# A change to a kernel

A Trainium2 kernel in raw Bass. Each change is traced through the code before it is run; then its result is given, and at the end why.

## The inputs

From the reference program:

~~~python
D_MODEL = 1024
BATCH = 1
SEQ = 1024
DEPTH = 2
DEC_BATCH = 8
DEC_SEQ = 8
PAST_LEN = 1024
PAGE_SIZE = 128
N_A_LAYERS = DEPTH // 2
N_B_LAYERS = DEPTH - N_A_LAYERS
N_HEADS = 16
HEAD_DIM = D_MODEL // N_HEADS
CONV_WIDTH = 3
D_FF = -(-8 * D_MODEL // (3 * 256)) * 256
PLE_DIM = 256
Q_BLOCK = 128
EPS = 1e-6
FORGET_BIAS_INIT = 3.0
kernel_name = "yoco_shortconv_forgetting_attn_step"
_drawn_inputs = setup_inputs
def setup_inputs(seed: int = 0) -> dict:
    key = jax.random.key(seed)
    ks = jax.random.split(key, 28)
    n_pages = PAST_LEN // PAGE_SIZE
    n_used = DEC_BATCH * n_pages
    n_pool = n_used + n_used // 4
    def nrm(k, shape, scale):
        return jax.random.normal(k, shape, jnp.float32) * scale
    return {
        'x_prompt': nrm(ks[0], (BATCH, SEQ, D_MODEL), 1.0),
        'x_sample': nrm(ks[1], (DEC_BATCH, DEC_SEQ, D_MODEL), 1.0),
        'state_conv': nrm(ks[2], (N_A_LAYERS, DEC_BATCH, CONV_WIDTH - 1, D_MODEL), 1.0),
        'cache_k': nrm(ks[3], (n_pool, PAGE_SIZE, N_HEADS, HEAD_DIM), 1.0),
        'cache_v': nrm(ks[4], (n_pool, PAGE_SIZE, N_HEADS, HEAD_DIM), 1.0),
        'cache_logf': jax.nn.log_sigmoid(FORGET_BIAS_INIT + nrm(ks[5], (n_pool, PAGE_SIZE, N_HEADS), 1.0)),
        'page_table': jax.random.permutation(ks[6], n_pool)[:n_used].reshape(DEC_BATCH, n_pages).astype(jnp.int32),
        'p_prompt': nrm(ks[7], (DEPTH, BATCH, SEQ, PLE_DIM), 1.0),
        'p_sample': nrm(ks[8], (DEPTH, DEC_BATCH, DEC_SEQ, PLE_DIM), 1.0),
        'norm_g': 1.0 + nrm(ks[9], (DEPTH, 4, D_MODEL), 0.02),
        'w_in': nrm(ks[10], (N_A_LAYERS, D_MODEL, 3 * D_MODEL), D_MODEL ** -0.5),
        'w_conv': nrm(ks[11], (N_A_LAYERS, CONV_WIDTH, D_MODEL), CONV_WIDTH ** -0.5),
        'w_out': nrm(ks[12], (N_A_LAYERS, D_MODEL, D_MODEL), D_MODEL ** -0.5),
        'g_kv': 1.0 + nrm(ks[13], (D_MODEL,), 0.02),
        'w_k': nrm(ks[14], (D_MODEL, D_MODEL), D_MODEL ** -0.5),
        'w_v': nrm(ks[15], (D_MODEL, D_MODEL), D_MODEL ** -0.5),
        'w_f': nrm(ks[16], (D_MODEL, N_HEADS), D_MODEL ** -0.5),
        'b_f': FORGET_BIAS_INIT + nrm(ks[17], (N_HEADS,), 0.1),
        'w_q': nrm(ks[18], (N_B_LAYERS, D_MODEL, D_MODEL), D_MODEL ** -0.5),
        'w_o': nrm(ks[19], (N_B_LAYERS, D_MODEL, D_MODEL), D_MODEL ** -0.5),
        'w_gate': nrm(ks[20], (DEPTH, D_MODEL, D_FF), D_MODEL ** -0.5),
        'w_up': nrm(ks[21], (DEPTH, D_MODEL, D_FF), D_MODEL ** -0.5),
        'w_down': nrm(ks[22], (DEPTH, D_FF, D_MODEL), D_FF ** -0.5),
        'w_ple': nrm(ks[23], (DEPTH, PLE_DIM, D_MODEL), PLE_DIM ** -0.5),
        'w_ple_gate': nrm(ks[24], (DEPTH, D_MODEL, D_MODEL), D_MODEL ** -0.5),
    }
def setup_inputs(seed=0):
    import zlib
    import numpy as np
    out = dict(_drawn_inputs(seed))
    spreads = {}
    factors = {'g_kv': 2.74}
    for name, (base, spread) in spreads.items():
        noise = np.random.default_rng([zlib.crc32(name.encode()), seed]).standard_normal(out[name].shape)
        drawn = base * np.exp(spread * noise) if base else spread * noise
        out[name] = __import__('jax').numpy.asarray(drawn.astype(out[name].dtype))
    for name, factor in factors.items():
        out[name] = (out[name] * factor).astype(out[name].dtype)
    return out
~~~

## The kernel

This version passes the check below. Parts that the changes do not touch are left out, as marked.

~~~python
from contextlib import ExitStack
import concourse.bass as bass
from concourse import mybir
F32 = mybir.dt.float32
F32R = mybir.dt.float32r
I32 = mybir.dt.int32
ALU = mybir.AluOpType
ACT = mybir.ActivationFunctionType
AX_X = mybir.AxisListType.X
ds = bass.ds
P = 128
D = 1024
C = D // P
SEQ = 1024
NB, NQ = 8, 8
NS = NB * NQ
T = SEQ + NS
H, DH = 16, 64
D_FF = 2816
PLE = 256
PAGE, NPG, POOL = 128, 8, 80
# ... lines 22 to 26 left out
TOKB = [(128 * i, 128) for i in range(8)] + [(SEQ, NS)]
NTB = len(TOKB)
# ... lines 29 to 37 left out
RAWS = 3
HLS = 2
# ... lines 40 to 45 left out
ROW_G, ROW_KV, ROW_CONV, ROW_STATE, NVEC = 0, 8, 9, 12, 28
REG = C * T * 4
B0 = 16640
A_H, A_XH, A_XL, A_Y, A_G = (B0 + i * REG for i in range(5))
A_RAW = B0 + 5 * REG
A_WH = A_RAW + RAWS * 4096
A_STG = A_WH + HLS * 4096
A_RB = A_STG + 8192
A_MISC = A_RB + 4352
def trunk(nc, ins, outs):
# ... lines 56 to 59 left out
     v_sample, logf_sample) = outs
    kT_dram = nc.dram_tensor("kT_scratch", [D, T], F32).ap()
    fsum_dram = nc.dram_tensor("fsum_scratch", [2, H, SEQ], F32R).ap()
    def sb(name, shape, dt, off):
        return nc.alloc_sbuf_tensor_at(name, shape, dt, offset=off)
# ... lines 65 to 103 left out
    off = A_MISC
# ... lines 105 to 114 left out
    ident = misc("ident", [P, P])
# ... lines 116 to 126 left out
    causal_r = sb("causal_r", [P, P], F32R, off + 512)
    ident_r = sb("ident_r", [P, P], F32R, off + 1024)
# ... lines 129 to 134 left out
    segm = misc("segm", [H, NS])
    one16 = misc("one16", [H, 1])
    fsum_new = misc("fsum_new", [H, NS])
    conv_rows = sb("conv_rows", [2 + 2 * NB, D], F32, A_STG)
    fz = sb("fz", [H, T], F32, A_G + 6 * T * 4)
    flog = sb("flog", [H, T], F32, A_G + 7 * T * 4)
    raw_first = sb("raw_first", [P, SEQ], F32, A_XL + 4352)
    raw_next = sb("raw_next", [P, SEQ], F32, A_RAW)
    aug = sb("aug", [P, SEQ], F32, A_RB)
    k_hh = [sb(f"k_hh{i}", [P, SEQ], F32R, A_XH + 16384 * i) for i in range(2)]
    k_low = [sb(f"k_low{i}", [DH + 4, SEQ], F32R, A_XH + 16384 * i + 4096) for i in range(2)]
    q_hl = [sb(f"q_hl{i}", [P, SEQ], F32R, A_XH + 16384 * i + 8192) for i in range(2)]
    q_high = [sb(f"q_high{i}", [DH + 4, SEQ], F32R, A_XH + 16384 * i + 12288) for i in range(2)]
# ... lines 148 to 160 stand in the diff
    v_page = sb("v_page", [P, NPG, D], F32, A_Y)
    sprob = sb("sprob", [P, NK + NS], F32, A_XL)
# ... lines 163 to 177 stand in the diff
    qdiag = [sb(f"qdiag{i}", [P, C, QW], F32, A_STG + 512 + 1024 * i) for i in range(2)]
    SSUM = {"n_ffn0": ssum, "n_kv": ssum_kv, "n_ffn1": ssum}
    PSQ = {"n_ffn0": psq, "n_kv": psq_kv, "n_ffn1": psq}
    with ExitStack() as ctx:
        psum = ctx.enter_context(nc.psum_tensor("psum", [P, 8, 512], F32))
        def sem(name):
            return ctx.enter_context(nc.semaphore(name))
# ... lines 185 to 194 left out
        x_landed = [sem(f"x_landed{i}") for i in range(NTB)]
        vec_tr, vec_done = sem("vec_tr"), sem("vec_done")
        tr_ready = sem("tr_ready")
        tr_act, tr_dve = sem("tr_act"), sem("tr_dve")
# ... lines 199 to 240 left out
        head_landed = [sem(f"head_landed{i}") for i in range(2)]
        head_raw_landed = [sem(f"head_raw_landed{i}") for i in range(2)]
        aug_landed = [sem(f"aug_landed{i}") for i in range(2)]
        low_split = sem("low_split")
# ... lines 245 to 253 stand in the diff
        qbd_zero, qbd_ready = sem("qbd_zero"), sem("qbd_ready")
        kpage_used = sem("kpage_used")
        st_ready, st_act, st_dve = sem("st_ready"), sem("st_act"), sem("st_dve")
        cum_ready, fb_ready = sem("cum_ready"), sem("fb_ready")
        ss_ready, ss_max, ss_exp = sem("ss_ready"), sem("ss_max"), sem("ss_exp")
        sp_step = sem("sp_step")
        spv_done, so_rows = sem("spv_done"), sem("so_rows")
        so_tr, so_taken = sem("so_tr"), sem("so_taken")
        passed = sem("passed")
# ... lines 263 to 292 stand in the diff
        V0 = SLAB0["v"]
        V_END = NT * (BLK0["v"] + 6)
        def v_unit_ready(tb, half):
# ... lines 296 to 340 left out
        def _(sp):
            def cols(w, c0, n=P, k=C):
                return w[:, ds(c0, n)].rearrange("(k p) n -> p k n", p=P)
            def load(n, src, k, width, i=None, per=0):
                slot = n % RAWS
# ... lines 346 to 351 left out
                sp.dma_start(raw[slot][:, :].rearrange("p (k n) -> p k n", k=k), src)\
                    .then_inc(raw_landed[slot], 16)
# ... lines 354 to 390 left out
            def load_raw(g):
                hh, mm = g % 2, g // 2
                sp.dma_start(head_raw(g)[0:DH, :], kT_dram[DH * g:DH * g + DH, 0:SEQ]).then_inc(head_raw_landed[hh], 16)
                sp.dma_start(head_raw(g)[DH:P, :], qo[DH * hh:DH * hh + DH, mm, 0:SEQ]).then_inc(head_raw_landed[hh], 16)
# ... lines 395 to 425 left out
            sp.wait_ge(pv_done, NPAIRS)
            for pg in range(4, NPG):
                load_k(0, pg)
            with sp.Fori(1, NB) as b:
                for pg in range(NPG):
                    sp.wait_ge(kpage_used, b * NPG + (pg + 1 - NPG))
                    load_k(b, pg)
            sp.wait_ge(kpage_used, NB * NPG)
# ... lines 434 to 442 left out
        def _(pool):
# ... lines 444 to 446 left out
            for tb, (t0, n) in enumerate(TOKB):
# ... lines 448 to 456 left out
                if tb == 0:
                    pool.memset(ident[:, :], 0.0).then_inc(consts, 1)
# ... lines 459 to 489 left out
            def store_rows(tr0, prompt, sample):
                for tb, (t0, n) in enumerate(TOKB):
                    pool.wait_ge(tr_act, tr0 + tb + 1)
                    pool.wait_ge(tr_dve, tr0 + tb + 1)
# ... lines 494 to 501 left out
            pool.dma_start(logf_sample.rearrange("b t h -> (b t) h"), lf[P - NS:P, 8, :]).then_inc(f_stored, 16)
# ... lines 503 to 511 left out
            def load_head(g):
                hh, mm = g % 2, g // 2
                keys = kT_dram[DH * g:DH * g + DH, 0:SEQ]
                queries = qo[DH * hh:DH * hh + DH, mm, 0:SEQ]
                if g > 1:
                    pool.wait_ge(s_ready, NI * (g - 1))
                else:
                    pool.wait_ge(slab_used, v_slab_used(2 * C))
                for half in range(2):
                    pool.dma_start(k_hh[hh][DH * half:DH * half + DH, :], keys).then_inc(head_landed[hh], 16)
                if g == 0:
                    pool.wait_ge(slab_used, v_slab_used(2 * C + 2))
                for half in range(2):
                    pool.dma_start(q_hl[hh][DH * half:DH * half + DH, :], queries).then_inc(head_landed[hh], 16)
                if g == 0:
                    pool.wait_ge(slab_used, v_slab_used(V_FIRST_CHUNKS - 1))
                pool.dma_start(q_high[hh][0:DH, :], queries).then_inc(head_landed[hh], 16)
# ... lines 529 to 531 left out
            def low_parts(g):
                hh = g % 2
                pool.wait_ge(head_raw_landed[hh], 32 * (g // 2 + 1))
                pool.wait_ge(head_landed[hh], 80 * (g // 2 + 1))
# ... lines 536 to 541 left out
            def store_v(tb):
                t0, n = TOKB[tb]
                pool.wait_ge(tr_act, TR_V + tb + 1)
                pool.wait_ge(tr_dve, TR_V + tb + 1)
# ... lines 546 to 548 left out
                else:
                    pool.dma_start(v_sample.rearrange("b t h d -> (b t) (h d)"), rows_out[NTB % 2][0:n, :])\
                        .then_inc(rows_stored[NTB % 2], 16)
# ... lines 552 to 564 left out
            def load_v(b):
                for pg in range(NPG):
                    pool.wait_ge(spv_done, b * (NPG + 1) + (pg + 1))
# ... lines 568 to 573 left out
            pool.memset(nexpand[:, :], 0.0).then_inc(consts, 1)
            pool.memset(qsel[:, :], 0.0).then_inc(consts, 1)
            pool.memset(wmask[:, :], 0.0).then_inc(consts, 1)
            pool.wait_ge(consts, 9)
            mask(nexpand[:, :], [[1, H], [0, NQ]], 0, -1, ALU.not_equal, -1.0)
            mask(qsel[:, :], [[0, H], [1, NQ]], 0, -1, ALU.not_equal, 1.0)
            mask(wmask[:, :], [[1, 120]], -56, 0)
            pool.wait_ge(consts, 12)
            mask(wmask[:, :], [[-1, 120]], 56, 1)
            for r in range(2):
                pool.wait_ge(rows_stored[r], 16 * 5)
            for i in range(2):
# ... lines 586 to 592 stand in the diff
                load_head(g)
                load_rows(g)
                low_parts(g)
# ... lines 596 to 603 stand in the diff
            ffn(1)
            for m in range(C - 1):
                pool.wait_ge(y_rows, NT * (m + 1))
                pool.dma_start(y_rows_of(m, 0, 8), yrow[m % 2][:, 0:8, :]).then_inc(y_stored[m % 2], 16)
                pool.dma_start(y_sample_of(m), yrow[m % 2][P - NS:P, 8, :]).then_inc(y_stored[m % 2], 16)
            pool.wait_ge(y_rows, NT * C)
            pool.dma_start(y_sample_of(C - 1), yrow[(C - 1) % 2][P - NS:P, 8, :]).then_inc(last_sample_stored, 16)
# ... lines 611 to 619 left out
        def _(act_e):
            A = nc.scalar.activation
            def hi(n, gain=None, i=None, per=0, multiplied=None):
# ... lines 623 to 632 left out
                if gain is None:
                    A(out[:, :], src[:, :], ACT.Copy).then_inc(hi_ready, 1)
# ... lines 635 to 661 left out
            def joint(name, y_, squares, post_row, pre_row, ffn_slab):
# ... lines 663 to 684 left out
                def first_taken(u, t):
                    t0, n = TILES[t]
                    act_e.wait_ge(acc_ready, ready(b0 + 8, t, True, u))
                    A((act, up_raw)[u][:, t0:t0 + n], acc(u, t), ACT.Copy).then_inc(acc_free, 1)
# ... lines 689 to 736 left out
            def keep_row(q):
                t0, n = TILES[q % NT]
                act_e.wait_ge(row_ready, q + 1)
                A(rbB[:, t0:t0 + n], psum[:, 7, 0:n], ACT.Copy).then_inc(row_kept, 1)
            def take_in(tb):
                t0, n = TOKB[tb]
                act_e.wait_ge(tr_ready, 2 * (TR_X + tb) + 1)
                A(h[:, 0:4, t0:t0 + n], psum[:, X_BANK[tb], :].rearrange("p (c t) -> p c t", c=4)[:, :, 0:n], ACT.Copy)\
                    .then_inc(tr_act, 1)
            def x_high(t):
                t0, n = TILES[t]
                act_e.wait_ge(tr_act, 3 * t + 3)
                act_e.wait_ge(tr_dve, 3 * t + 3)
# ... lines 750 to 764 left out
            def x_row_kept(t):
                t0, n = TILES[t]
                act_e.wait_ge(x_row, t + 1)
                A(rbB[:, t0:t0 + n], psum[:, 6 + t % 2, 0:n], ACT.Copy).then_inc(x_kept, 1)
            def row(tr0, tb, bank=None):
                g, r, n = tr0 + tb, ROWS0[tr0] + tb, TOKB[tb][1]
                bank = 2 * (g % 3) if bank is None else bank
# ... lines 772 to 774 left out
                A(rows_out[r % 2][0:n, 0:512], psum[0:n, bank, :], ACT.Copy).then_inc(tr_act, 1)
# ... lines 776 to 808 left out
            def ffn(layer):
# ... lines 810 to 847 left out
                def p_high(k):
                    t0, t1 = p_group(k)
                    act_e.wait_ge(p_tr, PGRPS * layer + k + 1)
                    A(pT_hi[:, :, t0:t1], psum[:, 6 + k % 2, :].rearrange("p (c t) -> p c t", c=2)[:, :, 0:t1 - t0],
                      ACT.Copy).then_inc(p_hi_ready, 1)
# ... lines 853 to 879 left out
                c0, post_row = layer * 22, ROW_G + 4 * layer + 3
# ... lines 881 to 888 left out
            def ple(layer, last_row):
                n0, b0 = SLAB0[f"pg{layer}"], BLK0[f"pg{layer}"]
                def embedded(m, t):
# ... lines 892 to 895 left out
                    A(emb_of(m, t), item_bank(g, t), ACT.Copy).then_inc(acc_free, 1)
# ... lines 897 to 932 left out
                def split_hi(t):
                    t0, n = TILES[t]
                    act_e.wait_ge(ple_added, NT * (C - 1) + t + 1)
                    A(xs_hi[:, :, t0:t0 + n], h[:, :, t0:t0 + n], ACT.Copy).then_inc(xs_hi_ready, 1)
                def chunk_rows(m, t):
# ... lines 938 to 940 left out
                    A(yrow[m % 2][:, 3 * t:3 * t + 3, :], psum[:, 6 + (NT * m + t) % 2, 0:3 * P]
                      .rearrange("p (b d) -> p b d", b=3), ACT.Copy).then_inc(y_rows, 1)
# ... lines 943 to 976 left out
            A(flog[:, :], flog[:, :], ACT.Exp, scale=-1.0).then_inc(f_act, 1)
            act_e.wait_ge(f_act, 2)
            A(flog[:, :], flog[:, :], ACT.Ln, bias=ones[0:H, :]).then_inc(f_act, 1)
# ... lines 980 to 990 left out
            A(fsum_hi[:, :], fsum[:, :], ACT.Copy).then_inc(f_act, 1)
# ... lines 992 to 994 left out
            A(v_inv[:, :], psum[:, 7, 0:NTB], ACT.Copy).then_inc(v_col_kept, 1)
            act_e.wait_ge(consts, 6)
            A(causal_r[:, :], causal[:, :], ACT.Copy).then_inc(mask_ready, 1)
            A(ident_r[:, :], ident[:, :], ACT.Copy).then_inc(mask_ready, 1)
            hi_v(7)
            hi_v(8)
            def aug_keys(hh):
                A(k_low[hh][DH:DH + 4, :], aug[DH:DH + 4, :], ACT.Copy).then_inc(aug_one, 1)
            def aug_queries(hh):
                A(q_high[hh][DH:DH + 4, :], aug[DH:DH + 4, :], ACT.Copy, scale=-1.0).then_inc(aug_one, 1)
            def value_row(tb):
# ... lines 1006 to 1013 left out
                A(dst, psum[0:n, k, :], ACT.Copy, scale=v_inv[0:n, tb:tb + 1]).then_inc(tr_act, 1)
            act_e.wait_ge(kT_stored, 16)
            act_e.wait_ge(v_col_kept, 1)
            for p in range(V_PASSES):
                for tb in range(3 * p, 3 * p + 3):
                    value_row(tb)
                for s in range(C * p + C + 1, min(C * p + 2 * C + 1, V_PASSES * C)):
# ... lines 1021 to 1023 left out
                        aug_keys(0)
                    elif s == V_FIRST_CHUNKS + 1:
                        aug_queries(0)
                    elif s == V_FIRST_CHUNKS + 3:
                        aug_keys(1)
# ... lines 1029 to 1061 stand in the diff
            def page_half(pg, count):
                act_e.wait_ge(st_ready, count)
                A(kT[pg // 4][:, 0:4, (pg % 4) * P:(pg % 4 + 1) * P],
                  psum[:, half_bank(pg, 0), :].rearrange("p (c t) -> p c t", c=4), ACT.Copy).then_inc(st_act, 1)
            def sample_exps(b, par):
                act_e.wait_ge(ss_max, b + 1)
                A(sprob[:, 0:NK], psum[:, 2 * par:2 * par + 2, :].rearrange("p a b -> p (a b)"), ACT.Exp,
                  bias=sstat[:, 2:3], accum_out=sstat[:, 3:4]).then_inc(ss_exp, 1)
                A(sprob[:, NK:NK + NS], psum[:, 7, 0:NS], ACT.Exp,
                  bias=sstat[:, 2:3], accum_out=sstat[:, 4:5]).then_inc(ss_exp, 1)
            def sample_probT(b, count):
                act_e.wait_ge(spv_done, b * (NPG + 1) + NPG + 1)
                act_e.wait_ge(st_ready, count + 1)
                A(sprobT[:, 0:4, :], psum[:, 4, :].rearrange("p (c t) -> p c t", c=4), ACT.Copy).then_inc(st_act, 1)
                act_e.wait_ge(st_ready, count + 3)
                A(sprobT[0:NS, 8, :], psum[0:NS, 6, 0:P], ACT.Copy).then_inc(st_act, 1)
            def out_back(b):
                act_e.wait_ge(so_tr, b + 1)
                cols = ds(b * NQ + SEQ, NQ)
                for i in range(2):
                    A(qo_pairs(0, DH, i, cols), po_pairs(0, DH, i), ACT.Copy).then_inc(so_taken, 1)
            def next_in(b, count):
# ... lines 1084 to 1086 left out
                A(lf_pageT[:, 0:512], psum[0:H, 4, :], ACT.Copy).then_inc(st_act, 1)
# ... lines 1088 to 1111 left out
            for t, (t0, n) in enumerate(TILES):
# ... lines 1113 to 1115 left out
                A(xs_hi[:, :, t0:t0 + n], qo[:, :, t0:t0 + n], ACT.Copy).then_inc(xs_hi_ready, 1)
# ... lines 1117 to 1119 left out
        def _(dve):
# ... lines 1121 to 1123 left out
            def lo(n, gain=None, i=None, per=0):
                part_hi, part = w_hi[n % HLS], raw[n % RAWS]
                out = w_lo[n % RAWS]
                dve.wait_ge(hi_ready, n + 1 if i is None else i * per + (n + 1))
                if gain is None:
                    V.tensor_tensor(out[:, :], part[:, :], part_hi[:, :].bitcast(F32), ALU.subtract).then_inc(lo_ready, 1)
# ... lines 1130 to 1157 left out
            def take_in(tb):
                t0, n = TOKB[tb]
                dve.wait_ge(tr_ready, 2 * (TR_X + tb) + 2)
                V.tensor_copy(h[:, 4:8, t0:t0 + n], psum[:, X_BANK[tb] + 1, :].rearrange("p (c t) -> p c t", c=4)[:, :, 0:n])\
                    .then_inc(tr_dve, 1)
            def x_low(t):
                t0, n = TILES[t]
                dve.wait_ge(tr_dve, 3 * t + 3)
# ... lines 1166 to 1173 left out
            def row(tr0, tb, bank=None):
                g, r, n = tr0 + tb, ROWS0[tr0] + tb, TOKB[tb][1]
                bank = 2 * (g % 3) + 1 if bank is None else bank
# ... lines 1177 to 1179 left out
                V.tensor_copy(rows_out[r % 2][0:n, 512:D], psum[0:n, bank, :]).then_inc(tr_dve, 1)
# ... lines 1181 to 1387 left out
            def ffn(layer):
                name = f"ffn{layer}"
                name_n = f"n_{name}"
                n0, b0, c0 = SLAB0[name], BLK0[name], layer * 22
# ... lines 1392 to 1629 left out
            V.memset(aug[DH:DH + 4, :], 1.0).then_inc(aug_one, 1)
            lo_v(7)
            lo_v(8)
            def value_row(tb):
# ... lines 1634 to 1637 left out
                if tb < 8:
                    dst = v_keys[:, tb, 512:D]
                else:
                    dve.wait_ge(fs_stored, 32)
                    dve.wait_ge(rows_stored[1], 16 * 4)
                    dst = rows_out[1][0:n, 512:D]
                V.tensor_scalar(dst, psum[0:n, k, :], v_inv[0:n, tb:tb + 1], None, ALU.mult).then_inc(tr_dve, 1)
# ... lines 1645 to 1648 left out
                for s in range(C * p + C + 1, min(C * p + 2 * C + 1, V_PASSES * C)):
                    lo_v(s)
            dve.wait_ge(tr_act, TR_V + NTB)
            dve.wait_ge(tr_dve, TR_V + NTB)
            dve.sem_inc(acc_free, V_PASSES * V_UNITS)
# ... lines 1654 to 1690 stand in the diff
                dve.wait_ge(st_ready, count)
                dve.sem_inc(kpage_used, 1)
                V.tensor_copy(kT[pg // 4][:, 4:8, (pg % 4) * P:(pg % 4 + 1) * P],
                              psum[:, half_bank(pg, 1), :].rearrange("p (c t) -> p c t", c=4)).then_inc(st_dve, 1)
            def queries(b, par):
                cols = ds(b * NQ + SEQ, NQ)
                qd = qdiag[par][:, :, :].rearrange("p (j i) n -> p j i n", i=2)
                for i in range(2):
                    copy(qd[0:DH, :, i, 16 * i:16 * i + NQ], qo_pairs(0, DH, i, cols)).then_inc(qbd_ready, 1)
                    copy(qd[DH:P, :, i, 16 * i + NQ:16 * i + 2 * NQ], qo_pairs(DH, P, i, cols)).then_inc(qbd_ready, 1)
            def sample_max(b, par):
# ... lines 1702 to 1704 left out
                V.reduce_max(sstat[:, 1:2], psum[:, 7, 0:NS], AX_X, negate=True).then_inc(sp_step, 1)
# ... lines 1706 to 1712 left out
            def sample_out(b, count, between=None):
                dve.wait_ge(spv_done, b * (NPG + 1) + NPG + 1)
                dve.wait_ge(st_ready, count + 2)
                V.tensor_copy(sprobT[:, 4:8, :], psum[:, 5, :].rearrange("p (c t) -> p c t", c=4)).then_inc(st_dve, 1)
                if between:
                    between()
                dve.wait_ge(spv_done, b * (NPG + 1) + 2 * (NPG + 1))
                V.tensor_scalar(o_rows[:, :], psum[:, 7, 0:2 * P], sstat[:, 6:7], None, ALU.mult).then_inc(so_rows, 1)
            def out_back(b):
                dve.wait_ge(so_tr, b + 1)
                cols = ds(b * NQ + SEQ, NQ)
                for i in range(2):
                    copy(qo_pairs(DH, P, i, cols), po_pairs(DH, P, i)).then_inc(so_taken, 1)
# ... lines 1726 to 1781 left out
        def _(pe):
            M = nc.tensor.matmul
# ... lines 1784 to 1823 left out
            def transposes_in(tr0, src_of):
                for tb, (t0, n) in enumerate(TOKB):
                    g = tr0 + tb
                    if g >= 3:
                        pe.wait_ge(tr_act, g - 2)
                        pe.wait_ge(tr_dve, g - 2)
# ... lines 1830 to 1840 left out
            def x_in(tb):
# ... lines 1842 to 1846 left out
                elif tb > 3:
                    pe.wait_ge(tr_act, tb - 2)
                    pe.wait_ge(tr_dve, tb - 2)
# ... lines 1850 to 1855 left out
            def x_inverse_row(t):
                pe.wait_ge(x_ready, t + 1)
                if t == 0:
                    pe.wait_ge(tr_act, NTB)
                    pe.wait_ge(tr_dve, NTB)
# ... lines 1861 to 2033 left out
            def ffn(layer):
                name = f"ffn{layer}"
                n0, b0, c0 = SLAB0[name], BLK0[name], layer * 22
# ... lines 2037 to 2175 left out
            def key_row(tb):
# ... lines 2177 to 2184 left out
                pe.wait_ge(tr_act, g)
                pe.wait_ge(tr_dve, g)
# ... lines 2187 to 2193 left out
            def forget_rows():
                pe.wait_ge(tr_act, TR_V)
                pe.wait_ge(tr_dve, TR_V)
# ... lines 2197 to 2201 left out
            def inverse_columns():
                pe.wait_ge(f_step, 6)
                nc.tensor.transpose(psum[0:H, 6, 0:P], lf[:, 8, :], ident[:, :]).then_inc(f_tr, 1)
# ... lines 2205 to 2208 left out
            for p in range(V_PASSES):
                for c in range(C):
# ... lines 2211 to 2213 left out
                    for tb in range(3 * p, 3 * p + 3):
                        t0, n = TOKB[tb]
                        xh, xl = xs_hi[:, c, t0:t0 + n], xs_lo[:, c, t0:t0 + n]
                        for half in range(2):
# ... lines 2218 to 2221 left out
                            elif c == 0:
                                pe.wait_ge((tr_act, tr_dve)[half], TR_V + tb - 2)
                            M(psum[0:n, k, :], xh, wh[:, cols], start=c == 0, stop=False)
                            M(psum[0:n, k, :], xh, wl[:, cols], start=False, stop=False)
                            ins = M(psum[0:n, k, :], xl, wh[:, cols], start=False, stop=c == C - 1)
# ... lines 2227 to 2231 left out
                        forget_rows()
                    elif s == 4:
                        inverse_columns()
            pe.wait_ge(mask_ready, 2)
# ... lines 2236 to 2317 stand in the diff
                for half in range(2):
                    if half:
                        pe.wait_ge(st_act, na + 1)
                    elif behind_probs:
# ... lines 2322 to 2324 left out
                    for c in range(4):
                        f0 = (4 * half + c) * P
                        ins = nc.tensor.transpose(psum[:, half_bank(pg, half), c * P:(c + 1) * P], kpage[pg][:, f0:f0 + P],
                                                  ident[:, :])
# ... lines 2329 to 2347 left out
            def forget_terms(out, of, first, last):
                for j in range(4):
                    ins = M(out(j), nexpand[:, rows4(j)], of, start=first, stop=last)
                return ins
            def sample_probs(b, na, nv):
                pe.wait_ge(ss_exp, b * 2 + 4)
                for g in range(3):
# ... lines 2355 to 2357 left out
                    for c in range(4 * g, min(4 * g + 4, 9)):
                        n = P if c < 8 else NS
                        ins = nc.tensor.transpose(psum[0:n, 4 + g, (c % 4) * P:(c % 4 + 1) * P],
                                                  sprob[:, c * P:c * P + n], ident[:, :])
                    ins.then_inc(st_ready, 1)
# ... lines 2363 to 2368 stand in the diff
                        ins = M(psum[rows4(j), 7, 0:2 * P], sprobT[:, pg, rows4(j)],
                                v_page[:, pg, 2 * P * j:2 * P * (j + 1)], start=pg == 0, stop=False)
                    ins.then_inc(spv_done, 1)
                for j in range(4):
                    ins = M(psum[rows4(j), 7, 0:2 * P], sprobT[0:NS, 8, rows4(j)],
                            v_new[:, 2 * P * j:2 * P * (j + 1)], start=False, stop=True)
                ins.then_inc(spv_done, 1)
            def out_back(b):
                pe.wait_ge(so_rows, b + 1)
                for i in range(2):
                    ins = nc.tensor.transpose(psum[:, 7, 2 * P + i * P:2 * P + (i + 1) * P], o_rows[:, i * P:(i + 1) * P],
                                              ident[:, :])
# ... lines 2381 to 2443 left out
def kernel(**inputs):
# ... lines 2445 to 2449 left out
    arrays, ins, outs = {}, [], []
    for name in _INS:
        a = _np.ascontiguousarray(inputs[name])
        arrays[f"in_{name}"] = a
        ins.append(nc.dram_tensor(f"in_{name}", a.shape, _mybir.dt.from_np(a.dtype), kind="ExternalInput").ap())
    for i, shape in enumerate(_OUTS):
        outs.append(nc.dram_tensor(f"out_{i}", shape, F32, kind="ExternalOutput").ap())
# ... lines 2457 to 2459 left out
~~~

## The check

Each version is built for the chip and then run in the instruction-level simulator with its race detector on. The run must end, and the outputs must be finite and agree with the reference within bounds. A version can fail by a data race, a semaphore race, a deadlock, NaN or inf, wrong values, a read of memory that it has not written, or a refusal by the build. The simulator fills memory that was never written with NaN and refuses most reads of bytes that still belong to an earlier tile.

## Change 1, to the kernel above

~~~diff
--- before.py
+++ after.py
@@ -148,13 +148,12 @@
     fsum = sb("fsum", [H, SEQ], F32, A_STG)
     fsum_hi = sb("fsum_hi", [H, SEQ], F32R, A_STG + 4096)
     fsum_lo = sb("fsum_lo", [H, SEQ], F32R, A_STG)
-    prob = [sb(f"prob{i}", [P, SEQ], F32, A_XL + 4736 + 4096 * i) for i in range(2)]
-    probT = [sb(f"probT{i}", [P, 8, P], F32, off) for i, off in
-             enumerate((A_XL, A_XL + 12928, A_XL + 17024, A_XL + 29792))]
+    probT = sb("probT", [P, 36, P], F32, A_XL)
+    rsum = sb("rsum", [P, 2 * 8], F32, A_XL + 18432)
+    rinv = sb("rinv", [P, 2 * 8, 1], F32, A_XL + 18496)
+    nmx = sb("nmx", [P, 8], F32, A_XL + 18560)
+    prob = [sb(f"prob{i}", [P, (1536, 1024)[i]], F32, A_XL + 18688 + 6144 * i) for i in range(2)]
     v_keys = sb("v_keys", [P, 8, D], F32, A_Y)
-    nmx = sb("nmx", [P, 8], F32, A_XL + 4608)
-    rsum = sb("rsum", [P, 2 * 8], F32, A_XL + 4096)
-    rinv = sb("rinv", [P, 2 * 8, 1], F32, A_XL + 4160)
     rinv_row = sb("rinv_row", [P, 512], F32, A_Y + 32768)
     NK = NPG * PAGE
     kT = [sb(f"kT{i}", [P, C, 512], F32, A_XH + 16384 * i) for i in range(2)]
@@ -163,15 +162,15 @@
     o_rows = sb("o_rows", [P, 2 * P], F32, A_STG + 2560)
     sstat = sb("sstat", [P, 8], F32, A_STG + 3584)
     kpage = [sb(f"kpage{i}", [P, D], F32, off) for i, off in
-             enumerate([A_RAW + 4096, A_RAW + 8192, A_WH, A_RB] + [A_XL + 4736 + 4096 * i for i in range(4)])]
-    k_newT = sb("k_newT", [P, C, NS], F32, A_XL + 21120)
+             enumerate([A_RAW + 4096, A_RAW + 8192, A_WH, A_RB] + [A_XL + 4352 + 4096 * i for i in range(4)])]
+    k_newT = sb("k_newT", [P, C, NS], F32, A_XL + 30240)
     lf_page = sb("lf_page", [P, NB * NPG, H], F32, A_STG + 4096)
-    nexpand = sb("nexpand", [H, P], F32, A_XL + 23680)
-    qsel = sb("qsel", [NQ, P], F32, A_XL + 24192)
-    wmask = sb("wmask", [NQ, 120], F32, A_XL + 24704)
-    cum_new = [sb(f"cum_new{i}", [H, NS], F32, A_XL + 25184 + 256 * i) for i in range(2)]
-    v_new = sb("v_new", [NS, D], F32, A_XL + 25696)
-    sprobT = sb("sprobT", [P, NPG + 1, P], F32, A_XL + 29792)
+    nexpand = sb("nexpand", [H, P], F32, A_XL + 32288)
+    qsel = sb("qsel", [NQ, P], F32, A_XL + 32800)
+    wmask = sb("wmask", [NQ, 120], F32, A_XL + 33312)
+    cum_new = [sb(f"cum_new{i}", [H, NS], F32, A_XL + 33792 + 256 * i) for i in range(2)]
+    v_new = sb("v_new", [NS, D], F32, A_XL + 20736)
+    sprobT = sb("sprobT", [P, NPG + 1, P], F32, A_XL + 24832)
     cum = sb("cum", [H, NK], F32, A_RAW)
     lf_pageT = sb("lf_pageT", [H, NK], F32, A_WH + 4096)
     QW = 32
@@ -245,9 +244,8 @@
         s_ready, s_max, exp_done = sem("s_ready"), sem("s_max"), sem("exp_done")
         pt_ready, pt_act, pt_dve = sem("pt_ready"), sem("pt_act"), sem("pt_dve")
         pv_done, rinv_s, o_taken = sem("pv_done"), sem("rinv_s"), sem("o_taken")
-        rinv_spread, rinv_row_ready = sem("rinv_spread"), sem("rinv_row_ready")
         tab_landed = sem("tab_landed")
-        new_landed = sem("new_landed")
+        new_landed, v_new_landed = sem("new_landed"), sem("v_new_landed")
         kpage_landed = [sem(f"kpage_landed{i}") for i in range(NPG)]
         vpage_landed = [sem(f"vpage_landed{i}") for i in range(NPG)]
         lfpage_landed = sem("lfpage_landed")
@@ -263,30 +261,40 @@
         block = ctx.enter_context(nc.Block())
         TR_X, TR_K, TR_V = 0, NTB, 2 * NTB
         ROWS0 = {TR_K: 0, TR_V: NTB - 8}
-        QBS = (7, 6, 1, 0, 5, 4, 3, 2)
+        QBS = (7, 3, 6, 0, 5, 1, 4, 2)
         NI = len(QBS)
         NITEMS, NPAIRS = NI * H, NI * H // 2
-        NG, HEADG = [], 0
-        for _qb in QBS:
-            NG.append(HEADG)
-            HEADG += 1 + (_qb > 3)
+        NGROUPS = NITEMS // 2
+        BLOCKS0 = (0, 12, 20, 28)
+        PAIRS = ((7, 6), (1, 0), (5, 4), (3, 2))
+        BLOCK_OF = {7: 0, 3: 8, 6: 12, 0: 19, 5: 20, 1: 26, 4: 28, 2: 33}
+        HEAD_SLOTS = 10
+        SPREAD_SLOT = 2
+        SLOTS = ((0, 1, 3), (4, 5), (6, 7), (8, 9))
+        def slot_of(G, j):
+            return HEAD_SLOTS * (G // 4) + SLOTS[G % 4][j]
+        def spread_slot(g):
+            return HEAD_SLOTS * (g + 1) + (SPREAD_SLOT if g < H - 1 else 0)
+        def turned(slot):
+            return slot + 1 - (slot >= SPREAD_SLOT)
+        def taken(slot):
+            return slot // 2 + 1 - (slot % 2 == 0 and slot >= SPREAD_SLOT)
+        def prob_cols(i):
+            n0 = 0 if i % 2 == 0 else QBS[(i - 1) % NI] + 1
+            return n0 * P, (n0 + QBS[i % NI] + 1) * P
         def qo_pairs(p0, p1, i, cols):
             return qo[p0:p1, :, cols].rearrange("p (j i) n -> p j i n", i=2)[:, :, i, :]
         def po_pairs(p0, p1, i):
             h0 = 16 * i + (NQ if p0 else 0)
             return psum[p0:p1, 7, 2 * P + i * P:2 * P + (i + 1) * P].rearrange("p (j n) -> p j n", j=4)[:, :, h0:h0 + NQ]
-        S_AT = (0, 2, 4, 0, 1, 3, 0, 2)
-        S_BACK = (2, 2, 5, 3, 3, 3, 3, 3)
+        def s_at(i):
+            if i % NI == 1:
+                return 4, 0
+            return (0, 2)[i // 2 % 2], prob_cols(i)[0]
         def s_view(i):
             nk = (QBS[i % NI] + 1) * P
-            b = S_AT[i % NI]
-            return psum[:, b, 0:nk] if nk <= 512 else psum[:, b:b + 2, :].rearrange("p a b -> p (a b)")[:, 0:nk]
-        def groups(i):
-            nb = QBS[i % NI] + 1
-            g = HEADG * (i // NI) + NG[i % NI]
-            return [(g, 0, nb)] if nb <= 4 else [(g, 0, 4), (g + 1, 4, nb - 4)]
-        def groups_through(i):
-            return groups(i)[-1][0] + 1
+            b, c0 = s_at(i)
+            return psum[:, b, 0:nk] if i % NI == 1 else psum[:, b:b + 2, :].rearrange("p a b -> p (a b)")[:, c0:c0 + nk]
         def o_view(u, qb):
             return psum[DH * u:DH * u + DH, 7, P * (qb // 2):P * (qb // 2) + P]
         V_PASSES, V_UNITS = 3, 6
@@ -586,7 +594,6 @@
                 pool.memset(qdiag[i][:, :, :], 0.0).then_inc(qbd_zero, 1)
             pool.dma_start(k_newT[:, :, :], kT_dram[:, SEQ:T].rearrange("(c p) t -> p c t", p=P))\
                 .then_inc(new_landed, 16)
-            pool.dma_start(v_new[:, :], v_sample.rearrange("b t h d -> (b t) (h d)")).then_inc(new_landed, 16)
             pool.wait_ge(tab_landed, 16)
             pool.wait_ge(qbd_zero, 2)
             for g in range(3, H):
@@ -596,8 +603,9 @@
                 if g < 3 + 8:
                     store_v(g - 3)
             pool.wait_ge(pv_done, NPAIRS)
-            pool.wait_ge(pt_ready, HEADG * H)
+            pool.wait_ge(pt_ready, turned(HEAD_SLOTS * H))
             pool.wait_ge(v_stored, 16 * 8)
+            pool.dma_start(v_new[:, :], v_sample.rearrange("b t h d -> (b t) (h d)")).then_inc(v_new_landed, 16)
             with pool.Fori(0, NB) as b:
                 load_v(b)
             joint(SLAB0["ffn1"])
@@ -1029,33 +1037,37 @@
                         A(warm[:, 5:6], eps_c[:, :], ACT.Exp)
             def exps(i):
                 act_e.wait_ge(s_max, i + 1)
-                if i >= 2:
-                    act_e.wait_ge(pt_ready, groups_through(i - 2))
-                A(prob[i % 2][:, 0:(QBS[i % NI] + 1) * P], s_view(i), ACT.Exp, bias=nmx[:, i % 4:i % 4 + 1],
+                if i >= 4:
+                    act_e.wait_ge(pt_ready, turned(slot_of(i // 2 - 2, -1)))
+                c0, c1 = prob_cols(i)
+                A(prob[i // 2 % 2][:, c0:c1], s_view(i), ACT.Exp, bias=nmx[:, i % 4:i % 4 + 1],
                   accum_out=rsum[:, i % 16:i % 16 + 1]).then_inc(exp_done, 1)
-            def take_probT(i):
-                for g, kb, nb in groups(i):
-                    if g % 2 == 0:
-                        act_e.wait_ge(pt_ready, g + 1)
-                        if i >= 4:
-                            act_e.wait_ge(pv_done, i // 2 - 1)
-                        A(probT[i % 4][:, kb:kb + nb, :], psum[:, 5, 0:nb * P].rearrange("p (c t) -> p c t", c=nb),
-                          ACT.Copy).then_inc(pt_act, 1)
+            def take_probT(G):
+                for j in range(len(SLOTS[G % 4])):
+                    slot, k = slot_of(G, j), BLOCKS0[G % 4] + 4 * j
+                    if G % 4 == 0 and j == 2 and G:
+                        take_rinv(G // 4 - 1)
+                    if slot % 2:
+                        continue
+                    act_e.wait_ge(pt_ready, turned(slot))
+                    if G >= 4:
+                        act_e.wait_ge(pv_done, 4 * (G // 4) - (3 if G % 4 == 0 else 0))
+                    A(probT[:, k:k + 4, :], psum[:, 5, :].rearrange("p (c t) -> p c t", c=4), ACT.Copy).then_inc(pt_act, 1)
             def take_rinv(g):
-                act_e.wait_ge(rinv_spread, g + 1)
+                act_e.wait_ge(pt_ready, turned(spread_slot(g)))
                 if g:
                     act_e.wait_ge(o_taken, g)
-                A(rinv_row[:, :], psum[:, 5, :], ACT.Copy).then_inc(rinv_row_ready, 1)
-            exps(0)
-            for i in range(NITEMS):
-                if i + 1 < NITEMS:
-                    exps(i + 1)
-                take_probT(i)
-                if i == 0:
+                A(rinv_row[:, :], psum[:, 5, :], ACT.Copy).then_inc(pt_act, 1)
+            for i in range(4):
+                exps(i)
+            for G in range(NGROUPS):
+                take_probT(G)
+                if G == 0:
                     act_e.wait_ge(acc_ready, V_END)
                     aug_queries(1)
-                if i % NI == 0 and i:
-                    take_rinv(i // NI - 1)
+                if G + 2 < NGROUPS:
+                    exps(2 * G + 4)
+                    exps(2 * G + 5)
             take_rinv(H - 1)
             act_e.sem_inc(st_act, 1 + 2)
             act_e.sem_inc(ss_exp, 2)
@@ -1654,37 +1666,42 @@
             def maxes(i):
                 dve.wait_ge(s_ready, i + 1)
                 V.reduce_max(nmx[:, i % 4:i % 4 + 1], s_view(i), AX_X, negate=True).then_inc(s_max, 1)
-            def take_probT(i):
-                for g, kb, nb in groups(i):
-                    if g % 2:
-                        dve.wait_ge(pt_ready, g + 1)
-                        if i >= 4:
-                            dve.wait_ge(pv_done, i // 2 - 1)
-                        V.tensor_copy(probT[i % 4][:, kb:kb + nb, :],
-                                      psum[:, 6, 0:nb * P].rearrange("p (c t) -> p c t", c=nb)).then_inc(pt_dve, 1)
+            def take_probT(G, j):
+                slot, k = slot_of(G, j), BLOCKS0[G % 4] + 4 * j
+                if slot % 2 == 0:
+                    return
+                dve.wait_ge(pt_ready, turned(slot))
+                if G >= 4:
+                    dve.wait_ge(pv_done, 4 * (G // 4) - (3 if G % 4 == 0 and j < 2 else 0))
+                V.tensor_copy(probT[:, k:k + 4, :], psum[:, 6, :].rearrange("p (c t) -> p c t", c=4)).then_inc(pt_dve, 1)
             def inverse(g):
                 dve.wait_ge(exp_done, NI * (g + 1))
                 c = NI * (g % 2)
                 V.reciprocal(rinv[:, c:c + NI, 0], rsum[:, c:c + NI]).then_inc(rinv_s, 1)
             def normed(g):
                 dve.wait_ge(pv_done, NI // 2 * (g + 1))
-                dve.wait_ge(rinv_row_ready, g + 1)
+                dve.wait_ge(pt_act, taken(spread_slot(g)))
                 r0 = DH * (g % 2)
                 for u in range(2):
                     ins = V.tensor_tensor(qo[r0:r0 + DH, g // 2, 0:SEQ].rearrange("p (j i n) -> p j i n", j=4, i=2)[:, :, 1 - u, :],
                                           psum[DH * u:DH * u + DH, 7, :].rearrange("p (j n) -> p j n", j=4),
                                           rinv_row[DH * u:DH * u + DH, :].rearrange("p (j n) -> p j n", j=4), ALU.mult)
                 ins.then_inc(o_taken, 1)
-            maxes(0)
-            maxes(1)
-            for i in range(NITEMS):
-                if i + 2 < NITEMS:
-                    maxes(i + 2)
-                if i % NI == 1 and i > 1:
-                    normed(i // NI - 1)
-                take_probT(i)
-                if i % NI == NI - 1:
-                    inverse(i // NI)
+            for i in range(4):
+                maxes(i)
+            for G in range(NGROUPS):
+                if G + 2 < NGROUPS:
+                    maxes(2 * G + 4)
+                take_probT(G, 0)
+                take_probT(G, 1)
+                if G + 2 < NGROUPS:
+                    maxes(2 * G + 5)
+                if G % 4 == 0:
+                    take_probT(G, 2)
+                    if G:
+                        normed(G // 4 - 1)
+                elif G % 4 == 3:
+                    inverse(G // 4)
             normed(H - 1)
             dve.sem_inc(st_dve, 1 + 1)
             def page_half(pg, count):
@@ -2236,82 +2253,89 @@
             pe.wait_ge(f_step, 8)
             def scores(i):
                 g, qb = i // NI, QBS[i % NI]
-                hh, b = g % 2, S_AT[i % NI]
+                hh, (b, c0) = g % 2, s_at(i)
                 if i % NI == 0:
                     pe.wait_ge(aug_landed[hh], 32 * (g // 2 + 1))
                     pe.wait_ge(low_split, 2 * g + 2)
-                if i >= S_BACK[i % NI]:
-                    pe.wait_ge(exp_done, i - S_BACK[i % NI] + 1)
+                if i % 2 == 0 and i >= 4:
+                    pe.wait_ge(exp_done, i - 2)
                 qs = slice(qb * P, (qb + 1) * P)
-                for part in range((qb + 4) // 4):
-                    k0 = 512 * part
+                for k0 in range(0, (qb + 1) * P, 512):
                     k1 = min(k0 + 512, (qb + 1) * P)
                     diag = k1 == (qb + 1) * P
-                    out = psum[:, b + part, 0:k1 - k0]
+                    bank, o0 = b + (c0 + k0) // 512, (c0 + k0) % 512
+                    out = psum[:, bank, o0:o0 + k1 - k0]
                     M(out, q_hl[hh][:, qs], k_hh[hh][:, k0:k1], start=True, stop=False)
                     M(out, q_high[hh][:, qs], k_low[hh][:, k0:k1], start=False, stop=not diag)
                     if diag:
-                        M(psum[:, b + part, k1 - k0 - P:k1 - k0], ident_r[:, :], causal_r[:, :], start=False,
+                        M(psum[:, bank, o0 + k1 - k0 - P:o0 + k1 - k0], ident_r[:, :], causal_r[:, :], start=False,
                           stop=True).then_inc(s_ready, 1)
-            def transpose_probs(i):
-                pe.wait_ge(exp_done, i + 1)
-                for g, kb, nb in groups(i):
-                    if g >= 2:
-                        pe.wait_ge((pt_act, pt_dve)[g % 2], g // 2)
-                    if i % NI == 1 and i > 1 and g % 2 == 0:
-                        pe.wait_ge(rinv_row_ready, i // NI)
-                    for c in range(nb):
-                        ins = nc.tensor.transpose(psum[:, 5 + g % 2, c * P:(c + 1) * P],
-                                                  prob[i % 2][:, (kb + c) * P:(kb + c + 1) * P], ident[:, :])
-                    ins.then_inc(pt_ready, 1)
-            def outputs(p):
-                head = 2 * p // NI
-                if p % (NI // 2) == 0 and p:
+            def transpose_probs(G, j):
+                slot = slot_of(G, j)
+                pe.wait_ge(exp_done, 2 * G + (1 if 4 * j + 4 <= QBS[2 * G % NI] + 1 else 2))
+                if slot >= 2 and not (slot % 2 == 0 and slot == SPREAD_SLOT + 2):
+                    pe.wait_ge((pt_act, pt_dve)[slot % 2], taken(slot - 2))
+                elif slot >= 2:
+                    pe.wait_ge(pt_act, taken(0))
+                for c in range(4):
+                    ins = nc.tensor.transpose(psum[:, 5 + slot % 2, c * P:(c + 1) * P],
+                                              prob[G % 2][:, (4 * j + c) * P:(4 * j + c + 1) * P], ident[:, :])
+                ins.then_inc(pt_ready, 1)
+            def outputs(head, p, slot):
+                if p == 0 and head:
                     pe.wait_ge(o_taken, head)
-                through = groups_through(2 * p + 1)
-                pe.wait_ge(pt_act, (through + 1) // 2)
-                pe.wait_ge(pt_dve, through // 2)
-                qb = [QBS[(2 * p + u) % NI] for u in range(2)]
+                pe.wait_ge(pt_act, taken(slot - slot % 2))
+                pe.wait_ge(pt_dve, taken(slot - 1 + slot % 2))
+                qb = PAIRS[p]
                 for c in range(qb[0] + 1):
                     for u in range(2):
                         if c <= qb[u]:
-                            ins = M(o_view(u, qb[u]), v_keys[:, c, DH * head:DH * head + DH], probT[(2 * p + u) % 4][:, c, :],
+                            ins = M(o_view(u, qb[u]), v_keys[:, c, DH * head:DH * head + DH], probT[:, BLOCK_OF[qb[u]] + c, :],
                                     start=c == 0, stop=c == qb[u])
                 ins.then_inc(pv_done, 1)
             def spread(g):
                 pe.wait_ge(rinv_s, g + 1)
-                pe.wait_ge(pt_act, HEADG // 2 * (g + 1) + (1 if g < H - 1 else 0))
-                for k in range(0, NI, 2):
+                pe.wait_ge(pt_act, taken(spread_slot(g) - 2))
+                for pair in PAIRS:
                     for u in range(2):
-                        qb = QBS[k + u]
-                        ins = M(psum[DH * u:DH * u + DH, 5, P * (qb // 2):P * (qb // 2) + P],
-                                rinv[:, NI * (g % 2) + k + u, :].broadcast_to([P, DH]), ident[:, :], start=True, stop=True)
-                ins.then_inc(rinv_spread, 1)
+                        k = QBS.index(pair[u])
+                        ins = M(psum[DH * u:DH * u + DH, 5, P * (pair[u] // 2):P * (pair[u] // 2) + P],
+                                rinv[:, NI * (g % 2) + k, :].broadcast_to([P, DH]), ident[:, :], start=True, stop=True)
+                ins.then_inc(pt_ready, 1)
             pe.wait_ge(tr_act, TR_V + NTB - 2)
             pe.wait_ge(tr_dve, TR_V + NTB - 2)
             scores(0)
-            pe.wait_ge(tr_act, TR_V + NTB - 1)
-            pe.wait_ge(tr_dve, TR_V + NTB - 1)
-            scores(1)
             pe.wait_ge(tr_act, TR_V + NTB)
             pe.wait_ge(tr_dve, TR_V + NTB)
-            for i in range(NITEMS):
-                if i + 2 < NITEMS:
-                    scores(i + 2)
-                transpose_probs(i)
-                if i % 2 == 0 and i:
-                    outputs(i // 2 - 1)
-                if i % NI == 0 and i:
-                    spread(i // NI - 1)
-            outputs(NPAIRS - 1)
+            for i in range(1, 4):
+                scores(i)
+            for G in range(NGROUPS):
+                g = G // 4
+                if G + 2 < NGROUPS:
+                    scores(2 * G + 4)
+                    scores(2 * G + 5)
+                for j in range(2):
+                    transpose_probs(G, j)
+                if G % 4 == 0:
+                    if g:
+                        outputs(g - 1, 2, slot_of(G - 1, 1))
+                        outputs(g - 1, 3, slot_of(G - 1, 1))
+                        spread(g - 1)
+                    transpose_probs(G, 2)
+                elif G % 4 == 2:
+                    outputs(g, 0, slot_of(G - 1, 1))
+                elif G % 4 == 3:
+                    outputs(g, 1, slot_of(G - 1, 1))
+            outputs(H - 1, 2, slot_of(NGROUPS - 1, 1))
+            outputs(H - 1, 3, slot_of(NGROUPS - 1, 1))
             spread(H - 1)
             pe.sem_inc(st_ready, 3)
             pe.sem_inc(spv_done, NPG + 1)
-            pe.wait_ge(pt_act, HEADG * H // 2)
-            pe.wait_ge(pt_dve, HEADG * H // 2)
+            pe.wait_ge(pt_act, taken(spread_slot(H - 1)))
+            pe.wait_ge(pt_dve, taken(HEAD_SLOTS * H - 1))
             pe.wait_ge(o_taken, H)
             pe.wait_ge(consts, 13)
-            pe.wait_ge(new_landed, 32)
+            pe.wait_ge(new_landed, 16)
             pe.wait_ge(lfpage_landed, 16 * NB * NPG)
             def page(b, pg, na, nv, behind_probs=False):
                 pe.wait_ge(kpage_landed[pg], b * 16 + 16)
@@ -2363,6 +2387,8 @@
             def sample_pv(b, na, nv):
                 pe.wait_ge(st_act, na + 3)
                 pe.wait_ge(st_dve, nv + 2)
+                if b == 0:
+                    pe.wait_ge(v_new_landed, 16)
                 for pg in range(NPG):
                     pe.wait_ge(vpage_landed[pg], b * 16 + 16)
                     for j in range(4):
~~~

### Trace

1. Hunks in order.
 - Buffers: `probT` becomes one [P,36,P] tile at A_XL (18432 bytes); `rsum`, `rinv`, `nmx` follow; `prob` is 1536 and 1024 columns at A_XL+18688 and +24832.
 - Sample buffers: `kpage[4..7]` at +4352, `v_new` at +20736, `sprobT` at +24832, `k_newT` at +30240, `nexpand`/`qsel`/`wmask`/`cum_new` at +32288 to +34304.
 - Semaphores: `rinv_spread` and `rinv_row_ready` go, `v_new_landed` comes.
 - Helpers: QBS order, slots, `turned`, `taken`, `s_at`.
 - Pool: the `v_new` load moves behind the prompt.
 - ACT, DVE, PE: the attention loops work on groups of two items.

2. Space. REG = 8*1088*4 = 34816. `probT` ends at 18432, `rsum` 18432–18496, `rinv` 18496–18560, `nmx` 18560–18592, `prob0` 18688–24832, `prob1` 24832–28928. `k_newT` is 8*64*4 = 2048: 30240–32288. `nexpand` 512 to 32800, `qsel` to 33312, `wmask` 480 to 33792, `cum_new` to 34304. All fit in 34816. `raw_first` is at A_XL+4352, 4096 long, to 8448, inside `probT` blocks 8–16. `probT` is first written after exps, and head 0's `raw_first` was consumed by `low_split` before scores(0) (`pe.wait_ge(low_split, 2 * g + 2)`). `raw_first` seems to serve head 0 only (`head_raw` is not printed); formerly it overlapped `prob0` at 4736 the same way.

3. Sample phase. `sprob` is [P,1024+64] at A_XL, 4352 bytes. `kpage4..7` run 4352–20736, `v_new` 20736–24832, `sprobT` 9*512 = 4608: 24832–29440. `load_k(0,4..7)` waits `pv_done` NPAIRS; these pages overlap `probT`, `rsum`, `rinv`, `nmx` and `prob0`'s first 2048 bytes. `probT` readers are the outputs matmuls, all done at NPAIRS. `prob0` (G even, last G=62) was transposed before outputs of G=63. In-order PE completes them before. `rinv` (18496) is read by spread(H-1) on PE after the last `outputs`. kpage7 is 4352+12288 = 16640 to 20736, covering `rinv`. Is `load_k(0,7)` ordered after spread(15)? The wait is `sp.wait_ge(pv_done, NPAIRS)` only; spread follows outputs on PE. Formerly `rinv` was at +4160 and `sprob` covered it; old kpage4 began at 4736, so the old kernel did not overlap `rinv`. In the new layout the SP DMA into `kpage[7]` overwrites `rinv` while spread(H-1) may still read it.

4. The question is whether anything between holds `load_k(0,7)`. `load_k` is defined in unprinted lines (395–425); its signature loads kpage[pg], incrementing `kpage_landed[pg]`. Printed text: `sp.wait_ge(pv_done, NPAIRS)`, `for pg in range(4, NPG): load_k(0, pg)`. The pages 0–3 were loaded before. The PE sequence is `outputs(H-1,2)`, `outputs(H-1,3)` with `ins.then_inc(pv_done,1)` on the last matmul, then `spread(H-1)`: `pe.wait_ge(rinv_s, g+1)`, `pe.wait_ge(pt_act, taken(spread_slot(g)-2))`, and 8 fp32 matmuls reading `rinv[:, NI*(g%2)+k, :]`.

5. Exact bytes. g=15: c = 8, `rinv` columns 8–15 at 18496+32 = 18528 to 18560. kpage[7] covers 16640–20736. Overlap holds. The matmuls are issued after the increment, so the `pv_done` wait does not order them. The Pool queue by contrast waits `pt_ready, turned(HEAD_SLOTS*H)`, which includes the spread, before `v_new`. SP has no such wait on printed lines.

6. Also `nmx` and `rsum` in the same range: `rsum` was read by `inverse(15)` on DVE, which increments `rinv_s`; pv_done reaching 64 does not wait on `rinv_s`. PE waits for `rinv_s` only in spread, after `outputs(H-1,3)`. So the DVE reciprocal, which follows `take_probT(63, 1)`, may also be unordered: outputs(15,3) waits `taken` for slot_of(63,1) = 159, that is, before `inverse(15)` finishes. The reciprocal reads `rsum` at 18432+32..18496 and writes `rinv`, both inside kpage[7].

7. Slot counters. Slots per head: 0,1,3 / 4,5 / 6,7 / 8,9, spread in 2 of the next head; spread_slot(0)=12, spread_slot(15)=160. `turned(12)` = 12: PE increments before: head 0 slots 0,1,3..9 are nine, head 1 slots 10, 11 (G=4, j 0,1), spread is the 12th. Correct. turned(0) = 1, turned(1) = 2, turned(3) = 3. turned(160) = 160 is 9 + 15*10 +1 = 160. Correct. `taken` even: slot 0 gives 1, 4 gives 2, 12 gives 6 (even slots 0,4,6,8,10,12). Odd: 1 gives 1, 3 gives 2, 9 gives 5. Correct.

8. Blocks. Pair (7,3) holds 12 blocks in three turns, (6,0) 8, (5,1) 8, (4,2) 8. Each turn writes four. BLOCK_OF matches: 6 at 12, 0 at 19, 5 at 20, 1 at 26, 4 at 28, 2 at 33. `prob_cols`: even 0..(qb+1)*128; odd follows, 1024–1536, 896–1024, 768–1024, 640–1024. Scores stay in banks: i=3 has c0=896, bank b+1 at o0 384; item 0's bank 4 holds qb 3 with 512 columns.

9. Shared score bank: even qb 6 uses bank b+1 columns 0–384 with `start=True`, then qb 0 uses 384–512. The second start clears bits after the first group finished, so sums stay. Does ACT/DVE read while PE writes? `maxes(2)` waits `s_ready` ≥ 3, while PE goes straight on to scores(3) writing bank b+1 of the same bank. `s_ready` for i=2 fires at its diag matmul's end; scores(3) starts next with only `i % 2 == 0` waits. So DVE reading banks 2–3 (item 2, `s_view` spans b:b+2) can coincide with PE writing bank 3 columns 384–512. No line orders these. The Trainium skill says two engines on one bank and quadrant collide even at disjoint columns.

10. Numbers for step 9: i=2, G=1, `s_at` gives bank 2; qb=6, 896 columns, banks 2 and 3 (0–384). i=3: c0=896, bank 2+896//512 = 3, o0=384. PE issues scores(2), scores(3) back to back; `maxes(2)` needs only s_ready 3. The same holds for exps(2) against maxes(3): `exps(2)` waits s_max 3 and reads banks 2–3 while `maxes(3)` reads bank 3 on DVE; reads against reads collide too. This recurs in three of the four groups of every head.

11. Whether the check sees it: a PSUM bank conflict counts as a race. Previously, items in flight had separate banks (S_AT 0,2,4,...), so the earlier layout had no such sharing. If the detector compares bytes rather than banks, step 9 may escape, but steps 3–6 remain as overlapping bytes.

12. Other orders. exps(i) overwrites prob[G%2] after `turned(slot_of(G-2,-1))`: closes. probT group reuse: G%4==0 waits pv_done 4g-3 for the first two turns (blocks 0–7 belong to qb 7, pair 0) and 4g for j=2 on DVE. Block 8–11 belong to qb 3, PAIRS index 3, done at 4g: closes. `nmx` i%4 reuse: maxes(i) waits s_ready i+1, whose even item waits exp_done i-2, covering exps(i-4) and, through PE order, the next item too. Spread in bank 5 waits for the prior even slot's copy. No cyclic wait appears: PE's outputs before transpose j=2 need slots already turned.

13. Weighing. The prompt's shared bank occurs first and in every head; the `kpage[7]` load over `rsum`/`rinv` is an unordered byte overlap at the handover. Both are races; no count error or cycle was found. The forecast is a data race, first at the shared score bank or, failing that, at `rinv`.

Verdict before the run: it fails with a data race (chance of passing: 12 in 100).

### Result

The version failed with a data race.

~~~text
PsumBankConflict: PSUM bank conflict (core 0): DVE READ(psum) and the earlier PE WRITE(psum) both use PSUM bank 3, partitions 0-31, and nothing orders them: the earlier instruction is PE instruction #9719 and engine DVE is only synchronized with PE instructions through #9716.
Prior Instruction I-19494 :  PE Matmult out=[dt.float32@psum_set+1920:[[4096, 128], [1, 128]]] in=[dt.float32r@causal_r_116_set:[[128, 128], [1, 128]], dt.float32r@ident_r_117_set:[[128, 128], [1, 128]]] start_tensor_calc=False stop_tensor_calc=True tile_size=(128, 128) tile_position=(0, 0)  update:S[s_ready]++1
Current Instruction I-7363 : DVE TensorReduce wait:S[s_ready]>=3 out=[dt.float32@nmx_147_set+2:[[8, 128], [1, 1]]] in=[dt.float32@psum_set+1024:[[4096, 128], [1, 896]]] op=AluOpType.max axis=AxisListType.X negate=True  update:S[s_max]++1
~~~

## Trying a fix

Steps 9 and 10 found it: `scores(3)` is PE #9719, writing bank 3 at byte 1920, and `maxes(2)` waits only for `S[s_ready]>=3`, PE #9716. Both readers must wait for the whole pair. Steps 3 to 6's `rinv` overwrite needs a `pt_ready` wait.

~~~diff
--- before.py
+++ after.py
@@ -433,4 +433,5 @@
                             .then_inc(lfpage_landed, 16)
             sp.wait_ge(pv_done, NPAIRS)
+            sp.wait_ge(pt_ready, turned(HEAD_SLOTS * H))
             for pg in range(4, NPG):
                 load_k(0, pg)
@@ -1037,5 +1038,5 @@
                         A(warm[:, 5:6], eps_c[:, :], ACT.Exp)
             def exps(i):
-                act_e.wait_ge(s_max, i + 1)
+                act_e.wait_ge(s_max, i // 2 * 2 + 2)
                 if i >= 4:
                     act_e.wait_ge(pt_ready, turned(slot_of(i // 2 - 2, -1)))
@@ -1665,5 +1666,5 @@
             dve.sem_inc(acc_free, V_PASSES * V_UNITS)
             def maxes(i):
-                dve.wait_ge(s_ready, i + 1)
+                dve.wait_ge(s_ready, i // 2 * 2 + 2)
                 V.reduce_max(nmx[:, i % 4:i % 4 + 1], s_view(i), AX_X, negate=True).then_inc(s_max, 1)
             def take_probT(G, j):
~~~

Each pair now passes from PE to DVE to ACT, and `exp_done` already guards the next write. PE issues both scores before the transposes that DVE awaits, so no cycle appears. `turned(160)` is 160 and includes `spread(15)`, which follows `inverse(15)`, so page 7 is held. The main remaining risk is `nexpand` and its neighbours, moved over bytes whose earlier users stand in left-out lines. Chance of passing: 80 in 100.

The patched version passed the check.

The run confirms that no reported fault remains with all three hunks; no hunk was run alone, and the patched version was not run on a chip.

It cures the bank fault. The cause's "at byte 1920" is wrong: the offset counts fp32 elements, 3*512 + 384. The pair wait is unneeded in a head's first group, whose items share no bank. The `pt_ready` wait holds pages 4 to 6 too, though only page 7 covers `rinv`.

## Why change 1 failed

The deciding rule is the Trainium skill's PSUM page: two engines may not access one bank and quadrant at once, even at disjoint columns. Before the change, `S_AT` never put two successive items in one bank and `S_BACK` held each write behind earlier exps, so `i + 1` was enough.

On a chip, where the accesses meet in time, colliding reads, reads against reads included, return mostly wrong data and raise `PSUM_COLLISION`.

The trace in hindsight. Steps 9 and 10 decided it: right items, right bank, right wait value, and the message names that pair.

Step 8 is false in "item 0's bank 4 holds qb 3": item 1 is qb 3 in bank 4; item 0 is qb 7 in banks 0–1.

Step 11's doubt whether bytes or banks are compared is settled: banks.

The `rinv`/`rsum` overlap with `kpage[7]` in steps 3–6 recounts correctly, but no run showed it as a failure, and it rests partly on the unprinted `load_k`. The patched version orders it with the wait on `pt_ready`, since the count of 160 includes `spread(H - 1)`, which itself waits for `rinv_s`.

To carry over. When a change packs two results into one PSUM bank and quadrant, check that any two accesses to it by different engines, reads included, are ordered one way or the other, even where columns are disjoint. Either a reader of the first result waits for the second result's matmuls, or those matmuls wait for the reader.
